# A change to a kernel

A Trainium2 kernel in Tile. Each change is traced through the code before it is run; then its result is given, and at the end why.

## The inputs

From the reference program:

~~~python
D_MODEL = 1024
BATCH = 1
SEQ = 128
DEPTH = 2
DEC_BATCH = 1
DEC_SEQ = 512
PAST_LEN = 128
GRID_W = 64
N_MIXERS = 2
N_CONV_LAYERS = (DEPTH + 1) // 2
N_SSD_LAYERS = DEPTH // 2
CONV_WIDTH = 2 * D_MODEL
CONV_K = 31
SSD_INNER = 2 * D_MODEL
SSD_HEAD_DIM = 64
SSD_HEADS = SSD_INNER // SSD_HEAD_DIM
SSD_GROUPS = 4
D_STATE = 128
SSD_CONV_K = 5
CHUNK = 128
XBC_DIM = SSD_INNER + 2 * SSD_GROUPS * D_STATE
SSD_PROJ_DIM = SSD_INNER + XBC_DIM + 2 * SSD_HEADS
EPS = 1e-6
kernel_name = 'conv_ssd_hybrid_diffusion_step'
_drawn_inputs = setup_inputs
def setup_inputs(seed: int = 0) -> dict:
    key = jax.random.key(seed)
    ks = jax.random.split(key, 32)
    f32 = jnp.float32
    nc, ns = N_CONV_LAYERS, N_SSD_LAYERS
    def nrm(k, shape, s):
        return jax.random.normal(k, shape, f32) * s
    def dt_bias(k):
        dt = jnp.exp(jax.random.uniform(k, (ns, SSD_HEADS), f32, math.log(1e-3), math.log(1e-1)))
        return dt + jnp.log(-jnp.expm1(-dt))
    state_shape = (DEC_BATCH, ns, SSD_HEADS, SSD_HEAD_DIM, D_STATE)
    return {
        'x_prompt': nrm(ks[0], (BATCH, SEQ, D_MODEL), 1.0),
        'x_sample': nrm(ks[1], (DEC_BATCH, DEC_SEQ, D_MODEL), 1.0),
        'state_fwd': nrm(ks[2], state_shape, 0.5),
        'state_bwd': nrm(ks[3], state_shape, 0.5),
        'c': nrm(ks[4], (DEC_BATCH, D_MODEL), 1.0),
        'c_ctx': nrm(ks[5], (D_MODEL,), 1.0),
        'ada_w': nrm(ks[6], (DEPTH, D_MODEL, 3 * D_MODEL), 0.5 * D_MODEL ** -0.5),
        'ada_b': nrm(ks[7], (DEPTH, 3 * D_MODEL), 0.02),
        'norm_g': 1.0 + nrm(ks[8], (DEPTH, D_MODEL), 0.1),
        'conv_w_in': nrm(ks[9], (nc, D_MODEL, 3 * CONV_WIDTH), D_MODEL ** -0.5),
        'conv_b_in': nrm(ks[10], (nc, 3 * CONV_WIDTH), 0.02),
        'conv_w_dw': nrm(ks[11], (nc, CONV_K, CONV_WIDTH), CONV_K ** -0.5),
        'conv_b_dw': nrm(ks[12], (nc, CONV_WIDTH), 0.02),
        'conv_ln_g': 1.0 + nrm(ks[13], (nc, CONV_WIDTH), 0.1),
        'conv_ln_b': nrm(ks[14], (nc, CONV_WIDTH), 0.02),
        'conv_w_out': nrm(ks[15], (nc, CONV_WIDTH, D_MODEL), CONV_WIDTH ** -0.5),
        'ssd_w_in': nrm(ks[16], (ns, D_MODEL, SSD_PROJ_DIM), D_MODEL ** -0.5),
        'ssd_w_conv': nrm(ks[17], (ns, SSD_CONV_K, XBC_DIM), SSD_CONV_K ** -0.5),
        'ssd_b_conv': nrm(ks[18], (ns, XBC_DIM), 0.02),
        'ssd_dt_bias_f': dt_bias(ks[19]),
        'ssd_dt_bias_b': dt_bias(ks[20]),
        'ssd_a_log_f': jnp.log(jax.random.uniform(ks[21], (ns, SSD_HEADS), f32, 1.0, 16.0)),
        'ssd_a_log_b': jnp.log(jax.random.uniform(ks[22], (ns, SSD_HEADS), f32, 1.0, 16.0)),
        'ssd_d': 1.0 + nrm(ks[23], (ns, SSD_HEADS), 0.1),
        'ssd_norm_g': 1.0 + nrm(ks[24], (ns, SSD_INNER), 0.1),
        'ssd_w_out': nrm(ks[25], (ns, SSD_INNER, D_MODEL), SSD_INNER ** -0.5),
        'final_norm_g': 1.0 + nrm(ks[26], (D_MODEL,), 0.1),
    }
def setup_inputs(seed=0):
    import zlib
    import numpy as np
    out = dict(_drawn_inputs(seed))
    spreads = {}
    factors = {'conv_b_in': 8.0, 'conv_b_dw': 6.715, 'conv_ln_b': 8.0, 'ssd_d': 5.682}
    for name, (base, spread) in spreads.items():
        noise = np.random.default_rng([zlib.crc32(name.encode()), seed]).standard_normal(out[name].shape)
        drawn = base * np.exp(spread * noise) if base else spread * noise
        out[name] = jnp.asarray(drawn.astype(out[name].dtype))
    for name, factor in factors.items():
        out[name] = (out[name] * factor).astype(out[name].dtype)
    return out
~~~

## The kernel

This version passes the check below. Parts that the changes do not touch are left out, as marked.

~~~python
from contextlib import ExitStack
import concourse.bass as bass
import concourse.tile as tile
from concourse import mybir
from concourse._compat import with_exitstack
F32 = mybir.dt.float32
F32R = mybir.dt.float32r
I32 = mybir.dt.int32
AF = mybir.ActivationFunctionType
ALU = mybir.AluOpType
P = 128
NT = 640
NP = 128
HN = 320
KD = 8
EPS = 1e-6
CK = 31
NH = 32
NG = 4
PW = 642
_C = {}
_n = 0
for _name, _w in (
    ("ng0", 8), ("ng1", 8), ("fg", 8), ("ada_b", 48), ("cond", 16), ("w_c", 24 * 5), ("b_c", 24),
    ("sn_g", 16), ("dtb", 1), ("alog", 1), ("sel", 2), ("eye", 128), ("d", 32),
):
    _C[_name] = (_n, _n + _w)
    _n += _w
NCST = _n
# ... lines 30 to 34 left out
def trunk(ctx: ExitStack, tc: tile.TileContext, a: dict):
    nc = tc.nc
    PSUM = bass.MemoryType.PSUM
    gp = ctx.enter_context(tc.tile_pool(name="gp", bufs=1))
    dr = ctx.enter_context(tc.tile_pool(name="dr", bufs=1, space=bass.MemoryType.DRAM))
    V, S, G, T = nc.vector, nc.scalar, nc.gpsimd, nc.tensor
    cst = gp.tile([P, NCST], F32, name="cst")
    nc.sync.dma_start(out=cst, in_=a["cst"][:, 0:NCST])
    cst0 = []
    def c(name, i=0, n=1):
        o = _C[name][0] + i
        if o >= NCST:
            return cst0[0][:, o - NCST : o - NCST + n]
        return cst[:, o : o + n]
    eye = c("eye", 0, 128)
    ones = gp.tile([P, P], F32, name="ones")
    V.memset(ones, 1.0)
    junk = gp.tile([P, 1], F32, name="junk1")
    epsb = gp.tile([P, 1], F32, name="epsb")
    V.memset(epsb, EPS)
    x = []
    for k in range(KD):
        x.append(gp.tile([P, NT], F32, name=f"x{k}"))
    def split_w(src, n, sub, pool=gp, bufs=(2, 3, 3)):
        wf = pool.tile([P, 1024], F32, tag="wf", bufs=bufs[0], name="wf")
        nc.sync.dma_start(out=wf[:, :n], in_=src)
        wh = pool.tile([P, 1024], F32R, tag="wh", bufs=bufs[1], name="wh")
        S.copy(out=wh[:, :n], in_=wf[:, :n])
        wl = pool.tile([P, 1024], F32R, tag="wl", bufs=bufs[2], name="wl")
        sub.tensor_sub(out=wl[:, :n], in0=wf[:, :n], in1=wh[:, :n].bitcast(F32))
        return wh, wl
    ap_ctx = ctx.enter_context(ExitStack())
    ap = ap_ctx.enter_context(tc.tile_pool(name="ap", bufs=1))
    scz = ap.tile([P, KD, 32], F32, name="scz")
    V.memset(scz, 0.0)
    S.activation(out=scz[:, :, 0:2], in_=c("cond", 0, 16).rearrange("p (k c) -> p k c", c=2), func=AF.Silu)
    S.activation(out=junk, in_=scz[:, 0, 0:1], func=AF.Sqrt, scale=0.0, bias=epsb)
    mod = [gp.tile([P, 12, 2, 2], F32, name=f"mod{l}") for l in range(2)]
    def shift(l, k, cd):
        return mod[l][:, k, 0, cd : cd + 1]
    def gain(l, m, cd):
        return mod[l][:, 8 + m // 2, m % 2, cd : cd + 1]
    def ada_load(l, b, wtile, nk):
        ws = []
        for k0 in range(0, KD, nk):
            w = wtile("wa")
            nc.sync.dma_start(out=w[:, 0 : nk * 256], in_=a["w_ada"][12 * l + b, :, k0 * 256 : (k0 + nk) * 256])
            ws += [w[:, k * 256 : k * 256 + 256] for k in range(nk)]
        return l, b, ws
    def ada_products(ws, ps):
        for k, w in enumerate(ws):
            q = k % 4 * 32
            T.matmul(ps[q : q + 32, 0:256], lhsT=scz[:, k, :], rhs=w, start=k < 4, stop=k >= 4)
        row = ap.tile([P, 256], F32, tag="ada_row", bufs=2, name="ada_row")
        S.copy(out=row, in_=ps[:, 0:256])
        return row
    def ada_turn(row, ps):
        for j in range(2):
            T.matmul(ps[:, 2 * j : 2 * j + 2], lhsT=row[:, j * 128 : j * 128 + 128], rhs=c("sel", 0, 2), start=True, stop=True)
    def ada_bias(l, b, ps, act=False):
        if act:
            for j in range(2):
                S.activation(out=mod[l][:, b, j], in_=ps[:, 2 * j : 2 * j + 2], func=AF.Identity, bias=c("ada_b", 24 * l + 2 * b + j))
        else:
            V.tensor_tensor(out=mod[l][:, b], in0=ps.rearrange("p (j c) -> p j c", c=2), in1=c("ada_b", 24 * l + 2 * b, 2).unsqueeze(2).broadcast_to([P, 2, 2]), op=ALU.add)
    def ada_block(l, b, ws, ps):
        ada_turn(ada_products(ws, ps), ps[:, 256:260])
        ada_bias(l, b, ps[:, 256:260])
    gsc = [gp.tile([P, KD, 2], F32, name=f"gsc{l}") for l in range(2)]
    def ada_scale(l, k):
        S.activation(out=gsc[l][:, k, :], in_=mod[l][:, k, 1], func=AF.Identity, scale=c(f"ng{l}", k), bias=c(f"ng{l}", k))
    EVEN = ((0, HN, 0), (HN, NT, 0))
    ODD = ((0, 384, 0), (384, NT, 128))
    def dense(ps, wh, wl, wcol, hi, lo, first, last, banks=EVEN):
        ws, wls = wh[:, wcol : wcol + 128], wl[:, wcol : wcol + 128]
        for n, (w, h) in enumerate(((ws, hi), (wls, hi), (ws, lo))):
            for b, (t0, t1, at) in enumerate(banks):
                T.matmul(ps[:, b, at : at + t1 - t0], lhsT=w, rhs=h[:, t0:t1], start=first and n == 0, stop=last and n == 2)
    def dense_all(ps, wh, wl, tiles, wofs, banks=EVEN):
        nk = len(tiles)
        for b, (t0, t1, at) in enumerate(banks):
            for k, (hi, lo) in enumerate(tiles):
                ws, wls = wh[:, wofs[k] : wofs[k] + 128], wl[:, wofs[k] : wofs[k] + 128]
                for n, (w, t) in enumerate(((ws, hi), (ws, lo), (wls, hi))):
                    T.matmul(ps[:, b, at : at + t1 - t0], lhsT=w, rhs=t[:, t0:t1], start=k == 0 and n == 0, stop=k == nk - 1 and n == 2)
    SEGS = ((0, slice(0, 64)), (1, slice(64, HN)))
    def halves(t):
        return t.rearrange("p (b n) -> p b n", b=2)
    def gated_residual(l, m, ps):
        for cd, sl in SEGS:
            xv = halves(x[m])[:, :, sl]
            V.scalar_tensor_tensor(out=xv, in0=ps[:, :, sl], scalar=gain(l, m, cd), in1=xv, op0=ALU.mult, op1=ALU.add)
    FIVE = tuple((ch * 128, 128) for ch in range(5))
    def column_sums(ps, tiles, parts=FIVE):
        for i, (t0, nt) in enumerate(parts):
            for n, t in enumerate(tiles):
                last = T.matmul(ps[0:nt, i : i + 1], lhsT=t[:, t0 : t0 + nt], rhs=ones[:, 0:1], start=n == 0, stop=n == len(tiles) - 1)
        return last
    def spread(ps, col, parts=FIVE):
        for i, (t0, nt) in enumerate(parts):
            last = T.matmul(ps[:, t0 : t0 + nt], lhsT=col[0:nt, i : i + 1].broadcast_to([nt, P]), rhs=eye[0:nt, 0:nt], start=True, stop=True)
        return ps[:, 0 : parts[-1][0] + parts[-1][1]], last
    QN = 160
    def quarter_sums(ps, t, first, last):
        for q in range(4):
            T.matmul(ps[q * 32 : q * 32 + 32, :], lhsT=ones[:, 0:32], rhs=t[:, q * QN : q * QN + QN], start=first, stop=last)
    def quarter_rstd(ps, n, rqt):
        r = rqt("rq")
        S.activation(out=r, in_=ps, func=AF.Sqrt, scale=1.0 / n, bias=epsb)
        V.reciprocal(out=r, in_=r)
        return r
    def quarter_spread(ps, r):
        for q in range(4):
            T.matmul(ps[:, q // 2, q % 2 * QN : q % 2 * QN + QN], lhsT=eye[:, 32 * q : 32 * q + 1].broadcast_to([P, P]), rhs=r, start=True, stop=True)
        return ps[:, :, 0:HN]
    def hbuf(name, dt=F32R):
        return gp.tile([P, NT], dt, tag="hT", bufs=16, name=name)
    def modulate(l, k, t, o, sub=V, act=False):
        hi, lo = hbuf("h_hi"), hbuf("h_lo")
        for cd, sl in SEGS:
# ... lines 155 to 162 left out
        sub.tensor_sub(out=lo, in0=o, in1=hi.bitcast(F32))
        return hi, lo
    def keep_order(begun):
        prev = {}
        for ins in nc.cur_bb.bb.instructions[begun:]:
            e = str(ins.engine)
            if e in prev:
                tc.add_manual_dep(ins, prev[e], mybir.DependencyInfo(mybir.DependencyClass.NoSync, mybir.DependencyReason.DATA), reason="order")
            prev[e] = ins.name
    first = {}
    h = []
    pa_ctx = ExitStack()
    pp = ctx.enter_context(tc.tile_pool(name="l0ps", bufs=1, space=PSUM))
    def mm(name):
        return pp.tile([P, 2, 512], F32, tag="mm", bufs=2, name=name)
    tm_ctx = ctx.enter_context(ExitStack())
    tmp = tm_ctx.enter_context(tc.tile_pool(name="tm", bufs=1))
    cst0.append(tmp.tile([P, NCST0], F32, name="cst0"))
    px_ctx = ExitStack()
    px = px_ctx.enter_context(tc.tile_pool(name="xps", bufs=1, space=PSUM))
    with tc.tile_pool(name="sp", bufs=1) as sp, tc.tile_pool(name="sps", bufs=1, space=PSUM) as sps:
        def stt(name):
            return sp.tile([P, NT], F32, tag="st", bufs=11, name=name)
        def wat(name):
            return sp.tile([P, 1024], F32, tag="wa", bufs=12, name=name)
        def ada(k):
            ada_block(*ada_load(0, k, wat, 4), sps.tile([P, 512], F32, tag="ada", bufs=2, name="ada"))
            ada_scale(0, k)
        def product(k, xr):
            h.append(modulate(0, k, xr[k], stt("modo"), V, k % 2 == 1))
            for (g, ps), (wh, wl) in zip(first, wfirst):
                dense(ps, wh, wl, k * 128, *h[k], k == 0, k == 7)
        for k in range(KD):
            nc.sync.dma_start(out=x[k], in_=a["x"][:, k, :])
        rps = px.tile([P, 2, 512], F32, tag="x", bufs=1, name="rps")
        with tc.high_priority(offset=1000):
# ... lines 199 to 202 left out
            pr0 = quarter_spread(rps, quarter_rstd(rps[:, 0, 320:480], 1024, lambda name: sp.tile([P, QN], F32, name=name)))
            rs0 = stt("rs0")
            S.copy(out=halves(rs0), in_=pr0)
        S.activation(out=junk, in_=rs0[:, 0:1], func=AF.Sigmoid)
# ... lines 207 to 210 left out
        first = [(16, mm("u16_")), (0, mm("u0_")), (17, px.tile([P, 2, 512], F32, tag="x", bufs=1, name="u17_"))]
        nc.sync.dma_start(out=cst0[0], in_=a["cst"][:, NCST : NCST + NCST0])
        xr = []
# ... lines 214 to 219 left out
    with tc.tile_pool(name="l0", bufs=1) as lp:
        def cs(name, dt=F32):
            return lp.tile([P, NT], dt, tag="cs", bufs=32, name=name)
        ssum = lp.tile([P, 2, QN], F32, name="ssum")
        LAG = 10
        Z_AT = {5: (0,), 10: (1,), 13: (2,), 14: (3, 4), 15: (5, 6)}
        Z_END = list(range(7, 16))
# ... lines 227 to 230 left out
        def z_more(n):
            for _ in range(min(n, len(Z_END))):
                z_tile(Z_END.pop(0))
        ahead = []
        def in_tile(mt):
            while len(ahead) < 2 and order:
                m = order.pop(0)
                ahead.append((m, split_w(a["w_in1"][m], 1024, G)))
            m, (wh, wl) = ahead.pop(0)
            assert m == mt
            ps = mm(f"u{mt}_")
            dense_all(ps, wh, wl, h, [k * 128 for k in range(KD)])
            return ps
        cv = [None] * 16
        eb = []
        for i in range(3):
            t = lp.tile([P, 2, 30], F32, name=f"eb{i}")
            G.memset(t, 0.0)
            eb.append(t)
        def sigmoid(i, psg):
            sg = tmp.tile([P, NT], F32, tag="tm", bufs=2, name="sg")
            S.activation(out=halves(sg), in_=psg[:, :, 0:HN], func=AF.Sigmoid, bias=c("b_in", 16 + i))
            return sg
        def gate(i, sg, psa):
            v = tmp.tile([P, NT], F32, tag="v", bufs=4, name="v")
            V.scalar_tensor_tensor(out=halves(v), in0=psa[:, :, 0:HN], scalar=c("b_in", i), in1=halves(sg), op0=ALU.add, op1=ALU.mult)
            return i, v
        def w_dw(i, tap):
            return c("w_dw", i * CK + tap)
        def rows(t):
            return t.rearrange("p (r w) -> p r w", w=64)
        def conv(items, npool, final=False):
            order = sorted((t for t in range(CK) if t != 15), key=lambda t: -abs(t - 15))
            late, taps = order[:npool], order[npool:]
            accs = [cvp.tile([P, 1024], F32, tag="cva", bufs=2, name="cva")[:, 0:NT] for _ in items]
# ... lines 266 to 274 left out
            for (i, v), acc in zip(items, accs):
# ... lines 276 to 285 left out
                pr = lp.tile([P, 2, 15, 15], F32, tag="pr", bufs=1, name="seam")
# ... lines 287 to 292 left out
                for tap in late:
                    d = tap - 15
                    lo, hi = max(0, -d), min(64, 64 - d)
                    tp = lp.tile([P, 10, 52], F32, tag="tp", bufs=3, name="tp")
# ... lines 297 to 306 left out
        def ln_sums(i, ps):
            sq = tmp.tile([P, NT], F32, tag="tm", bufs=2, name="sq")
            S.activation(out=sq, in_=cv[i], func=AF.Square)
            for t, s in ((cv[i], 0), (sq, QN)):
                quarter_sums(ps[:, s : s + QN], t, True, True)
            if i:
                V.tensor_add(out=ssum, in0=ssum, in1=ps[:, 0 : 2 * QN].rearrange("p (a n) -> p a n", a=2))
            else:
                V.tensor_copy(out=ssum, in_=ps[:, 0 : 2 * QN].rearrange("p (a n) -> p a n", a=2))
        sz = [None] * 16
        def side(i):
            ps = mm("side")
            row = None
            if loaded:
                l, b, ws = loaded.pop(0)
                row = ada_products(ws, ps[:, 0, :])
            if i >= 0:
                ln_sums(i, ps[:, 1, :])
            if late:
                loaded.append(ada_load(*late.pop(0), cst_w, 2))
            return row and (l, b, row)
        def turned(sd, ps):
            if sd:
                l, b, row = sd
                ada_turn(row, ps[:, 0, HN : HN + 4])
                return lambda: ada_bias(l, b, ps[:, 0, HN : HN + 4])
            return lambda: None
        def gated(i):
            psg = in_tile(16 + i)
            sg = sigmoid(i, psg)
            sd = side(i - 6)
            psa = in_tile(i)
            bias = turned(sd, psa)
            item = gate(i, sg, psa)
            bias()
            return item
        def z_tile(j):
            ps = in_tile(32 + j)
            sz[j] = cs(f"sz{j}")
            S.activation(out=halves(sz[j]), in_=ps[:, :, 0:HN], func=AF.Silu, bias=c("b_in", 32 + j))
        def cst_w(name):
            return cs(name)
# ... lines 349 to 352 left out
        cvp = pa_ctx.enter_context(tc.tile_pool(name="cvps", bufs=1, space=PSUM))
# ... lines 354 to 371 left out
        def w_out1(depth):
            while len(wahead) < depth and worder:
                wahead.append(split_w(*worder.pop(0), G if len(worder) > 21 else V))
        def w_next():
            w_out1(2)
            return wahead.pop(0)
        z_more(1)
        pst = cvp.tile([P, 1024], F32, tag="cva", bufs=2, name="pst").rearrange("p (a n) -> p a n", a=2)
        for i in range(LAG, 16):
            sq = tmp.tile([P, NT], F32, tag="tm", bufs=2, name="sq")
# ... lines 382 to 387 left out
        mr = lp.tile([P, 2, QN], F32, name="mr")
        todo = []
        def then(ins):
            if todo:
                tc.add_manual_dep(ins.ins, todo[-1].ins.name, mybir.DependencyInfo(mybir.DependencyClass.NoSync, mybir.DependencyReason.DATA), reason="order")
            todo.append(ins)
        with tc.high_priority(offset=1000):
# ... lines 395 to 397 left out
            msq = lp.tile([P, QN], F32, name="msq")
# ... lines 399 to 403 left out
            mu = tmp.tile([P, NT], F32, tag="tm", bufs=2, name="mu")
            rl = tmp.tile([P, NT], F32, tag="tm", bufs=2, name="rl")
            pmr = [cvp.tile([P, 1024], F32, tag="cva", bufs=2, name="pmr").rearrange("p (b n) -> p b n", b=2) for _ in range(2)]
# ... lines 407 to 412 left out
        def normalise(i):
            t = cvp.tile([P, 1024], F32, tag="cva", bufs=2, name="cn")[:, 0:NT]
            then(V.tensor_sub(out=t, in0=cv[i], in1=mu))
            then(V.tensor_mul(out=t, in0=t, in1=rl))
            S.activation(out=t, in_=t, func=AF.Silu, scale=c("ln_g", i), bias=c("ln_b", i))
            scaled.append(t)
        def gate_z(i):
            then(V.tensor_mul(out=sz[i], in0=scaled[i], in1=sz[i]))
            hi = cs("y_hi", F32R) if i < 9 else hbuf("y_hi")
            S.copy(out=hi, in_=sz[i])
            lo = cs("y_lo", F32R)
            G.tensor_sub(out=lo, in0=sz[i], in1=hi.bitcast(F32))
            yh.append(hi)
            yl.append(lo)
        for i in range(17):
# ... lines 428 to 433 left out
            if i:
                gate_z(i - 1)
        S.activation(out=junk, in_=yh[15][:, 0:1].bitcast(F32), func=AF.Sqrt, scale=0.0, bias=epsb)
        def mo(name):
            return cvp.tile([P, 1024], F32, tag="cva", bufs=2, name=name).rearrange("p (b n) -> p b n", b=2)
        for k in range(KD):
            ada_scale(1, k)
        sqs = []
        for pi, (m0, nm) in enumerate(((0, 3), (3, 3), (6, 2))):
            if pi != 1:
                loaded += [ada_load(1, 8 + pi + b, cst_w if pi else lambda name: hbuf(name, F32), 2) for b in range(2)]
            pss = [(mm if pi == 0 and j < 2 or pi and j else mo)(f"o{m0 + j}_") for j in range(nm)]
            for kp in range(8):
                wh, wl = w_next()
# ... lines 448 to 451 left out
            for j in range(nm):
# ... lines 453 to 460 left out
                else:
                    sqs.append(sq)
        wfirst = [split_w(a["w_dt"], 1024, V), split_w(a["w_xbc"][0], 1024, V)]
        pgs = []
        def gates(n):
            for _ in range(n):
                if not pgs or len(pgs[-1][1]) == 2:
                    pgs.append((mo("ada"), []))
                l, b, ws = loaded.pop(0)
                pgs[-1][1].append((l, b, ada_products(ws, pgs[-1][0][:, len(pgs[-1][1]), :])))
        rps = mm("rps")
        gates(2)
        quarter_sums(rps[:, 0, HN : HN + QN], acc, True, False)
        for n, sq in enumerate(sqs):
            quarter_sums(rps[:, 0, HN : HN + QN], sq, False, n == 1)
        gates(2)
        rs1 = quarter_spread(rps, quarter_rstd(rps[:, 0, HN : HN + QN], 1024, lambda name: lp.tile([P, QN], F32, name=name)))
        for ps, blocks in pgs:
            for n, (l, b, row) in enumerate(blocks):
                ada_turn(row, ps[:, n, 256:260])
                ada_bias(l, b, ps[:, n, 256:260])
        first = [mm("dt"), mm("xs")]
        h = []
        xr = []
        for k in range(KD):
            xr.append(cs("xr"))
            V.tensor_mul(out=halves(xr[k]), in0=halves(x[k]), in1=rs1)
            h.append(modulate(1, k, xr[k], cs("modo"), V, k % 2 == 1))
            for ps, (wh, wl) in zip(first, wfirst):
                dense(ps, wh, wl, k * 128, *h[k], k == 0, k == 7, ODD)
    tm_ctx.close()
    ap_ctx.close()
    l1_ctx = ctx.enter_context(ExitStack())
    lp = l1_ctx.enter_context(tc.tile_pool(name="l1", bufs=1))
    if True:
        def t2k(name):
            return lp.tile([P, 656], F32, tag="xs", bufs=3, name=name)
        def tnt(name):
            return t2k(name)[:, 0:NT]
        def in_tile(name, src):
            ps = mm(name)
            wh, wl = split_w(src, 1024, V)
            dense_all(ps, wh, wl, h, [k * 128 for k in range(KD)], ODD)
            return ps
        up = []
        for i in range(2):
            t = lp.tile([P, 646], F32, name=f"up{i}")
# ... lines 508 to 512 left out
        def evacuate(ps):
            u = up[nup[0] % 2]
            nup[0] += 1
            S.copy(out=u[:, 2:130], in_=ps[:, 0, 0:NP])
            S.copy(out=halves(u[:, 132:644]), in_=ps[:, :, 128:384])
            return u
        msk = lp.tile([P, P], I32, name="msk")
        nc.sync.dma_start(out=msk, in_=a["msk"])
        colt = [lp.tile([P, 5, P], F32, name=f"cols{n}") for n in (1, 2)]
        cols1, cols2 = ([t[:, ch, :] for ch in range(5)] for t in colt)
        decb = lp.tile([P, P, 3], F32, name="decb")
        acd = dr.tile([P, 384], F32, name="acd")
        decd = dr.tile([P, 3], F32, name="decd")
        def at(back, ch, h):
            return 64 * back + 32 * (ch // 3) + h, ch % 3 * 128
        def tr(name):
            return lp.tile([P, NT], F32, tag="yhl", bufs=8, name=name)[:, 0:384]
        def chunks(t):
            return t.rearrange("p (c l) -> p c l", l=128)
        xr, rp, e, q, t, u, v, one = (tr(n) for n in ("xr", "rp", "e", "q", "t", "u", "v", "one"))
        G.memset(xr, 0.0)
        G.memset(one, 1.0)
        G.memset(chunks(one)[0:64, :, 0:1], 0.0)
        G.memset(chunks(one)[64:128, :, 127:128], 0.0)
        an = lp.tile([P, 1], F32, name="an")
        S.activation(out=an, in_=c("alog"), func=AF.Exp)
        pdt = first[0]
        for r in (0, 64):
            S.activation(out=xr[r : r + 32, :], in_=pdt[r : r + 32, 0, 0:384], func=AF.Identity, bias=c("dtb")[r : r + 32, :])
            V.tensor_scalar(out=xr[r + 32 : r + 64, 0:256], in0=pdt[r + 32 : r + 64, 1, 128:384], scalar1=c("dtb")[r + 32 : r + 64, :], scalar2=None, op0=ALU.add)
        first[1] = evacuate(first[1])
        pa_ctx.close()
        pq = ctx.enter_context(tc.tile_pool(name="l1ps", bufs=1, space=PSUM))
        V.scalar_tensor_tensor(out=e, in0=xr, scalar=-1.0, in1=xr, op0=ALU.mult, op1=ALU.min)
        S.activation(out=e, in_=e, func=AF.Exp)
        V.tensor_scalar(out=rp, in0=xr, scalar1=0.0, scalar2=None, op0=ALU.max)
        S.activation(out=v, in_=rp, func=AF.Exp, scale=-1.0)
        V.tensor_scalar(out=q, in0=e, scalar1=2.0, scalar2=None, op0=ALU.add)
        V.reciprocal(out=q, in_=q)
        V.tensor_mul(out=t, in0=e, in1=q)
        V.tensor_mul(out=t, in0=t, in1=t)
        V.tensor_scalar(out=u, in0=t, scalar1=1.0 / 17, scalar2=None, op0=ALU.mult)
        for n in (15, 13, 11, 9, 7, 5, 3):
            V.scalar_tensor_tensor(out=u, in0=u, scalar=1.0 / n, in1=t, op0=ALU.add, op1=ALU.mult)
        V.tensor_scalar(out=u, in0=u, scalar1=1.0, scalar2=2.0, op0=ALU.add, op1=ALU.mult)
        V.tensor_mul(out=q, in0=q, in1=u)
        V.tensor_mul(out=v, in0=v, in1=q)
        V.tensor_add(out=v, in0=v, in1=rp)
        S.activation(out=v, in_=v, func=AF.Ln)
        V.tensor_mul(out=e, in0=e, in1=q)
        V.tensor_add(out=e, in0=e, in1=rp)
        V.tensor_scalar(out=q, in0=e, scalar1=an, scalar2=-1.0, op0=ALU.mult, op1=ALU.mult)
        ac = rp
        V.tensor_tensor_scan(out=ac[0:64, :], data0=one[0:64, :], data1=q[0:64, :], initial=0.0, op0=ALU.mult, op1=ALU.add)
        V.tensor_tensor_scan(out=ac[64:128, ::-1], data0=one[64:128, ::-1], data1=q[64:128, ::-1], initial=0.0, op0=ALU.mult, op1=ALU.add)
        nc.sync.dma_start(out=acd, in_=ac)
        V.tensor_sub(out=chunks(t)[0:64], in0=chunks(ac)[0:64, :, 127:128].broadcast_to([64, 3, 128]), in1=chunks(ac)[0:64])
        V.tensor_sub(out=chunks(t)[64:128], in0=chunks(ac)[64:128, :, 0:1].broadcast_to([64, 3, 128]), in1=chunks(ac)[64:128])
        V.scalar_tensor_tensor(out=v, in0=xr, scalar=0.0, in1=v, op0=ALU.min, op1=ALU.add)
        V.tensor_sub(out=v, in0=ac, in1=v)
        ea = u
        S.activation(out=ea, in_=ac, func=AF.Exp)
        S.activation(out=t, in_=t, func=AF.Exp)
        V.tensor_mul(out=t, in0=t, in1=e)
        de = lp.tile([P, 3], F32, name="de")
        V.tensor_copy(out=de[0:64, :], in_=chunks(ea)[0:64, :, 127])
        V.tensor_copy(out=de[64:128, :], in_=chunks(ea)[64:128, :, 0])
        nc.sync.dma_start(out=decd, in_=de)
        nc.sync.dma_start(out=decb, in_=decd.unsqueeze(0).broadcast_to([P, P, 3]))
        for n, z in enumerate((v, ea, t, e)):
            pt = pq.tile([P, 512], F32, tag="b", bufs=3, name="pt")
            for ch in range(3):
                T.transpose(pt[:, ch * 128 : ch * 128 + 128], z[:, ch * 128 : ch * 128 + 128], eye)
            pv = pt[:, 0:384].rearrange("p (c d b h) -> p c d b h", c=3, d=2, b=2)
            cv_ = colt[n // 2][:, :, 64 * (n % 2) : 64 * (n % 2) + 64].rearrange("p c (d h) -> p c d h", d=2)
            S.copy(out=cv_[:, 0:3], in_=pv[:, :, :, 0, :])
            V.tensor_copy(out=cv_[:, 3:5], in_=pv[:, 0:2, :, 1, :])
        def xbc(name, j, tag, bufs):
            u = evacuate(in_tile(name, a["w_xbc"][j])) if j else first.pop()
            acc = lp.tile([P, PW], F32, tag=tag, bufs=bufs, name=name)
            S.activation(out=acc, in_=u[:, 0:PW], func=AF.Identity, scale=c("w_c", j * 5), bias=c("b_c", j))
            for d in range(1, 5):
                V.scalar_tensor_tensor(out=acc, in0=u[:, d : d + PW], scalar=c("w_c", j * 5 + d), in1=acc, op0=ALU.mult, op1=ALU.add)
            silu[name] = S.activation(out=acc, in_=acc, func=AF.Silu)
            return acc
        silu = {}
        def cofs(ch):
            return 0 if ch == 0 else 2 + ch * 128
        D8 = lambda ap: ap.rearrange("p (h q) -> p h q", h=8)
        def bc64(cols, o):
            return cols[:, o : o + 8].unsqueeze(2).broadcast_to([P, 8, 64])
        grp = {}
        def to_tokens(src, dst):
            for c0, c1 in ((1, 5), (0, 1)):
                pt = pq.tile([P, 512], F32, tag="tr", bufs=1, name="ptx")
                for ch in range(c0, c1):
                    T.transpose(pt[:, (ch - c0) * 128 : (ch - c0) * 128 + 128], src[:, cofs(ch) : cofs(ch) + 128], eye)
                S.copy(out=dst[:, c0:c1, :], in_=pt[:, 0 : (c1 - c0) * 128].rearrange("p (c n) -> p c n", n=128))
        def phase_x(g):
            xt = lp.tile([P, 5, 512], F32, tag="xt", bufs=2, name="xt")
            grp[g] = dict(xt=[xt[:, ch, :] for ch in range(5)])
            for j in range(4):
                xs = xbc("xs", 4 * g + j, "xs", 3)
                to_tokens(xs, xt[:, :, j * 128 : j * 128 + 128])
                yield
        def phase_bc(g):
            B = xbc("B", 16 + g, "bc", 2)
            Bt = lp.tile([P, 5, 128], F32, tag="Bt", bufs=1, name="Bt")
            to_tokens(B, Bt)
            yield
            C = xbc("C", 20 + g, "bc", 2)
            grp[g].update(B=B, Bt=Bt, C=C, silu=silu["C"])
            yield
        last_spread = {}
        def phase_z(g):
            zt = grp[g]["zt"] = lp.tile([P, 4, NT], F32, tag="zs", bufs=1, name="zs")
            for j in range(4):
                with ExitStack() as hold:
                    if g and j == 2:
                        hold.enter_context(tc.issue_after(last_spread[g - 1].ins))
                    ps = in_tile("pz", a["w_z"][4 * g + j])
                zh = halves(zt[:, j])
                S.activation(out=zh[:, :, 64:HN], in_=ps[:, :, 128:384], func=AF.Silu)
                S.activation(out=zh[:, :, 0:64], in_=ps[:, 0, 0:NP].rearrange("p (b n) -> p b n", b=2), func=AF.Silu)
                yield
        def phase_b(g):
# ... lines 639 to 641 left out
            for st, key, c0 in ((sf, "st_f", 1), (sb, "st_b", 4)):
                st[c0] = lp.tile([P, 512], F32, tag="st", bufs=6, name=f"{key}{c0}")
                nc.sync.dma_start(out=st[c0], in_=a[key][g])
            def chunk_state(ch, back):
                xw = lp.tile([P, 512], F32, tag="xw", bufs=2, name="xw")
                G.tensor_mul(out=D8(xw), in0=D8(xt[ch]), in1=bc64(cols2[ch], 32 * back + o8))
                ps = pq.tile([P, 512], F32, tag="b", bufs=3, name="pst")
                T.matmul(ps, lhsT=Bt[:, ch, :], rhs=xw, start=True, stop=True)
                return ps
            def chain(step, back):
                st = sb if back else sf
                ch = 4 - step if back else 1 + step
                nx = ch - 1 if back else ch + 1
                ps = chunk_state(ch, back)
                st[nx] = lp.tile([P, 512], F32, tag="st", bufs=6, name="stn")
                r, col = at(back, ch, o8)
                dec = decb[:, r : r + 8, col // 128].unsqueeze(2).broadcast_to([P, 8, 64])
                G.tensor_mul(out=D8(st[nx]), in0=D8(st[ch]), in1=dec)
                V.tensor_add(out=st[nx], in0=st[nx], in1=ps)
            def spare(name):
                return pq.tile([P, 512], F32, tag="b", bufs=3, name=name) if g < 3 else pq.tile([P, 512], F32, tag="tr", bufs=1, name=name)
            def final_prompt(back):
                ps = chunk_state(0, back)
                o = lp.tile([P, 512], F32, tag="st", bufs=6, name="stp")
                S.copy(out=o, in_=ps)
                nc.sync.dma_start(out=a["o_st"][back, g], in_=o)
            def decays(ch):
                gfs = []
                for hq in range(2):
                    gf = lp.tile([P, 512], F32, tag="gf", bufs=5, name="gf").rearrange("p (h n) -> p h n", h=4)
                    gb = lp.tile([P, 512], F32, tag="gf", bufs=5, name="gb").rearrange("p (h n) -> p h n", h=4)
                    for back, gt in enumerate((gf, gb)):
                        o = 32 * back + o8 + 4 * hq
                        r, col = at(back, ch, o8 + 4 * hq)
                        nc.sync.dma_start(out=gt, in_=acd[r : r + 4, col : col + 128].unsqueeze(0).broadcast_to([P, 4, 128]))
                        G.tensor_sub(out=gt, in0=gt, in1=cols1[ch][:, o : o + 4].unsqueeze(2).broadcast_to([P, 4, 128]))
                    V.copy_predicated(out=gf, mask=msk.unsqueeze(1).broadcast_to([P, 4, 128]), data=gb)
                    with ExitStack() as hold:
                        if True:
                            hold.enter_context(tc.issue_after(grp[g]["silu"].ins))
                        S.activation(out=gf, in_=gf, func=AF.Exp)
                    gfs.append(gf)
                return gfs
            def chunk_y(ch, gfs):
                l0 = cofs(ch)
                pcb = pq.tile([P, 512], F32, tag="b", bufs=3, name="pcb")
                T.matmul(pcb[:, 0:128], lhsT=B[:, l0 : l0 + 128], rhs=C[:, l0 : l0 + 128], start=True, stop=True)
                for gf in gfs:
                    V.tensor_mul(out=gf, in0=gf, in1=pcb[:, 0:128].unsqueeze(1).broadcast_to([P, 4, 128]))
                cbd = lp.tile([P, 1], F32, tag="cbd", bufs=2, name="cbd")
                V.scalar_tensor_tensor(out=pcb[:, 128:256], in0=pcb[:, 0:128], scalar=1.0, in1=eye, op0=ALU.mult, op1=ALU.mult, accum_out=cbd)
                co = lp.tile([P, 8], F32, tag="co", bufs=2, name="co")
                V.scalar_tensor_tensor(out=co, in0=cols2[ch][:, 96 + o8 : 104 + o8], scalar=cbd, in1=c("d", o8, 8), op0=ALU.mult, op1=ALU.add)
                y = lp.tile([P, 512], F32, tag="y", bufs=2, name="y")
                G.tensor_mul(out=D8(y), in0=D8(xt[ch]), in1=co.unsqueeze(2).broadcast_to([P, 8, 64]))
                if ch:
                    for st, o in ((sf, 64 + o8), (sb, 96 + o8)):
                        po = pq.tile([P, 512], F32, tag="b", bufs=3, name="po")
                        T.matmul(po, lhsT=C[:, l0 : l0 + 128], rhs=st[ch], start=True, stop=True)
                        yo = lp.tile([P, 512], F32, tag="yo", bufs=2, name="yo")
                        V.tensor_mul(out=D8(yo), in0=D8(po), in1=bc64(cols1[ch], o))
                        G.tensor_add(out=y, in0=y, in1=yo)
                py = pq.tile([P, 512], F32, tag="b", bufs=3, name="py")
# ... lines 705 to 707 left out
                yt = lp.tile([P, 512], F32, tag="yo", bufs=2, name="yt")
                S.copy(out=yt, in_=py)
                pt = spare("pty")
                for j in range(4):
                    T.transpose(pt[:, j * 128 : j * 128 + 128], y[:, j * 128 : j * 128 + 128], eye)
                V.tensor_add(out=yt, in0=yt, in1=pt)
                zt = grp[g]["zt"]
                if ch:
# ... lines 716 to 729 left out
            for j in range(4):
                for lst in (yh, yl):
                    lst.append(lp.tile([P, NT], F32R, tag="yhl", bufs=8, name="yhl") if g < 3 else hbuf("yhl"))
            def normalised(sides):
# ... lines 734 to 736 left out
                for j in range(4):
                    sqs = []
                    for b in sides:
                        sqs.append(lp.tile([P, 512], F32, tag="xw", bufs=2, name="ysq"))
# ... lines 741 to 745 left out
                r = lp.tile([P, QN], F32, tag="rq", bufs=1, name="rq")[rows]
                S.activation(out=r, in_=sums[rows], func=AF.Sqrt, scale=1.0 / 512, bias=epsb[rows])
                V.reciprocal(out=r, in_=r)
                for b in sides:
                    for q in (2 * b, 2 * b + 1):
                        last_spread[g] = T.matmul(ps[b][:, q % 2 * QN : q % 2 * QN + QN], lhsT=eye[rows, 32 * q : 32 * q + 1].broadcast_to([rows.stop - rows.start, P]), rhs=r, start=True, stop=True)
                for j in range(4):
                    t = zt[:, j]
                    for b in sides:
                        sl = slice(b * HN, b * HN + HN)
                        V.scalar_tensor_tensor(out=t[:, sl], in0=t[:, sl], scalar=c("sn_g", 4 * g + j), in1=ps[b][:, 0:HN], op0=ALU.mult, op1=ALU.mult)
                    S.copy(out=yh[j][:, tok], in_=t[:, tok])
                    V.tensor_sub(out=yl[j][:, tok], in0=t[:, tok], in1=yh[j][:, tok].bitcast(F32))
                    yield
            order = (4, 3, 2, 1, 0) if g < 3 else (4, 3, 0, 2, 1)
            gfs = decays(order[0])
            for n, ch in enumerate(order):
                if n < 3:
                    chain(n, 1)
# ... lines 765 to 774 left out
        def out2(g):
            yh, yl = grp[g]["yh"], grp[g]["yl"]
            for mp in range(4):
                wh, wl = split_w(a["w_out2"][g, mp], 1024, G)
                for j in range(2):
                    ps = mm("o2")
                    dense_all(ps, wh, wl, list(zip(yh, yl)), [k * 256 + j * 128 for k in range(4)])
                    gated_residual(1, 2 * mp + j, ps)
                yield
        AHEAD = 1000
        PRE = True
        def rest(*gens):
            for g in gens:
                for _ in g:
                    pass
        rest(phase_x(0))
        for g in range(NG):
            rest(phase_bc(g))
            rest(phase_z(g))
            if g:
                rest(out2(g - 1))
            with tc.high_priority(offset=AHEAD):
                rest(phase_b(g))
            if g < 3:
                rest(phase_x(g + 1))
        yh, yl = grp[3]["yh"], grp[3]["yl"]
        w = {}
        for mp in range(4):
            if mp < 3:
                wh, wl = split_w(a["w_out2"][3, mp], 1024, V)
                for k in range(4):
                    w[k, mp] = wh[:, k * 256 : k * 256 + 256], wl[:, k * 256 : k * 256 + 256]
                continue
            wf = gp.tile([P, 1024], F32, tag="wf", bufs=2, name="wf")
            nc.sync.dma_start(out=wf, in_=a["w_out2"][3, mp])
            for kp in range(2):
                wh, wl = hbuf("wh3")[:, 0:512], hbuf("wl3")[:, 0:512]
                S.copy(out=wh, in_=wf[:, kp * 512 : kp * 512 + 512])
                V.tensor_sub(out=wl, in0=wf[:, kp * 512 : kp * 512 + 512], in1=wh.bitcast(F32))
                for k in range(2):
                    w[2 * kp + k, mp] = wh[:, k * 256 : k * 256 + 256], wl[:, k * 256 : k * 256 + 256]
        parts = ((0, 128), (128, 128), (256, 64))
        for b in (1, 0):
            tok = slice(b * HN, b * HN + HN)
            acc = lp.tile([P, HN], F32, tag="xs", bufs=3, name="acc")
            for m in range(KD):
                ps = mm("o2")[:, 0, 0:HN]
                for k in range(4):
                    wh, wl = (z[:, m % 2 * 128 : m % 2 * 128 + 128] for z in w[k, m // 2])
                    for n, (wt, t) in enumerate(((wh, yh[k]), (wh, yl[k]), (wl, yh[k]))):
                        T.matmul(ps, lhsT=wt, rhs=t[:, tok], start=k == 0 and n == 0, stop=k == 3 and n == 2)
                for cd, sl in SEGS:
                    xv = x[m][:, tok][:, sl]
                    V.scalar_tensor_tensor(out=xv, in0=ps[:, sl], scalar=gain(1, m, cd), in1=xv, op0=ALU.mult, op1=ALU.add)
                if m == 0:
                    S.activation(out=acc, in_=x[m][:, tok], func=AF.Square)
                else:
                    sq = lp.tile([P, HN], F32, tag="xs", bufs=3, name="sq")
# ... lines 833 to 835 left out
            ps = pq.tile([P, 512], F32, tag="b", bufs=3, name="rps")
            column_sums(ps[:, 384:387], [acc, sq], parts)
            rc = gp.tile([P, 5], F32, tag="rc", bufs=1, name="rc")
            for p, cols in ((P, slice(0, 2)), (64, slice(2, 3))):
                S.activation(out=rc[0:p, cols], in_=ps[0:p, 384:387][:, cols], func=AF.Sqrt, scale=1.0 / 1024, bias=epsb[0:p])
                V.reciprocal(out=rc[0:p, cols], in_=rc[0:p, cols])
            rs, _ = spread(ps, rc, parts)
            for k in range(KD):
                o = lp.tile([P, 512], F32, tag="st", bufs=6, name="fo")[:, 0:HN]
                V.scalar_tensor_tensor(out=o, in0=x[k][:, tok], scalar=c("fg", k), in1=rs, op0=ALU.mult, op1=ALU.mult)
                nc.sync.dma_start(out=a["o_y"][:, k, tok], in_=o)
def layout(inp):
    import numpy as np
# ... lines 849 to 857 left out
    wo = f["conv_w_out"][0].reshape(8, 2, P, 1024)
    for i, (m0, nm) in enumerate(((0, 3), (3, 3), (6, 2))):
        z[f"w_out1_{i}"] = con(wo[:, :, :, m0 * 128 : (m0 + nm) * 128].transpose(0, 2, 1, 3)).reshape(8, P, 2 * nm * 128)
    wi = f["ssd_w_in"][0]
    z["w_xbc"] = con(wi[:, 2048:5120].reshape(KD, P, 24, 128).transpose(2, 1, 0, 3)).reshape(24, P, 1024)
    z["w_z"] = con(wi[:, 0:2048].reshape(KD, P, 16, 128).transpose(2, 1, 0, 3)).reshape(16, P, 1024)
    def rows4(v):
        return np.concatenate([v[0:32], v[0:32], v[32:64], v[32:64]])
# ... lines 866 to 871 left out
    def put(name, arr):
        lo, hi = _C[name]
        cs[: arr.shape[0], lo:hi] = arr
    def cols(v):
        return v.reshape(-1, P).T
# ... lines 877 to 900 left out
OUTS = {"o_y": (P, KD, NT), "o_st": (2, NG, P, 512)}
def unlayout(o_y, o_st):
    import numpy as np
    y = np.ascontiguousarray(o_y.transpose(2, 1, 0)).reshape(2, HN, 1024)
    st = np.ascontiguousarray(o_st.reshape(2, NG, P, 8, 64).transpose(0, 1, 3, 4, 2)).reshape(2, 1, 1, NH, 64, 128)
    return (
        np.ascontiguousarray(y[:, :64]).reshape(1, NP, 1024),
        np.ascontiguousarray(y[:, 64:]).reshape(1, NT - NP, 1024),
        st[0],
        st[1],
    )
def kernel(**inputs):
# ... lines 913 to 917 left out
    for n, v in arrays.items():
        aps[n] = nc.dram_tensor(n, v.shape, mybir.dt.from_np(v.dtype), kind="ExternalInput").ap()
    for n, s in OUTS.items():
        aps[n] = nc.dram_tensor(n, s, F32, kind="ExternalOutput").ap()
# ... lines 922 to 926 left out
~~~

## The check

Each version is built for the chip and then run in the instruction-level simulator with its race detector on. The run must end, and the outputs must be finite and agree with the reference within bounds. A version can fail by a data race, a semaphore race, a deadlock, NaN or inf, wrong values, a read of memory that it has not written, or a refusal by the build. The simulator fills memory that was never written with NaN and refuses most reads of bytes that still belong to an earlier tile. Tile gives a tile its slot at its first write; tiles of one tag take their slots in the order in which the code first writes them, while other ready work may be reordered; a deadlock over slots is found when the kernel is built.

## Change 1, to the kernel above

~~~diff
--- before.py
+++ after.py
@@ -13,6 +13,7 @@
 NP = 128
 HN = 320
 KD = 8
+WB, GF = (2, 2, 3), 7
 EPS = 1e-6
 CK = 31
 NH = 32
@@ -55,7 +56,10 @@
     x = []
     for k in range(KD):
         x.append(gp.tile([P, NT], F32, name=f"x{k}"))
-    def split_w(src, n, sub, pool=gp, bufs=(2, 3, 3)):
+    wp_ctx = ctx.enter_context(ExitStack())
+    wp = [wp_ctx.enter_context(tc.tile_pool(name="wp", bufs=1)), (2, 3, 3)]
+    def split_w(src, n, sub, pool=None, bufs=None):
+        pool, bufs = pool or wp[0], bufs or wp[1]
         wf = pool.tile([P, 1024], F32, tag="wf", bufs=bufs[0], name="wf")
         nc.sync.dma_start(out=wf[:, :n], in_=src)
         wh = pool.tile([P, 1024], F32R, tag="wh", bufs=bufs[1], name="wh")
@@ -490,8 +494,10 @@
                 dense(ps, wh, wl, k * 128, *h[k], k == 0, k == 7, ODD)
     tm_ctx.close()
     ap_ctx.close()
+    wp_ctx.close()
     l1_ctx = ctx.enter_context(ExitStack())
     lp = l1_ctx.enter_context(tc.tile_pool(name="l1", bufs=1))
+    wp[:] = lp, WB
     if True:
         def t2k(name):
             return lp.tile([P, 656], F32, tag="xs", bufs=3, name=name)
@@ -534,59 +540,61 @@
         G.memset(one, 1.0)
         G.memset(chunks(one)[0:64, :, 0:1], 0.0)
         G.memset(chunks(one)[64:128, :, 127:128], 0.0)
-        an = lp.tile([P, 1], F32, name="an")
-        S.activation(out=an, in_=c("alog"), func=AF.Exp)
-        pdt = first[0]
-        for r in (0, 64):
-            S.activation(out=xr[r : r + 32, :], in_=pdt[r : r + 32, 0, 0:384], func=AF.Identity, bias=c("dtb")[r : r + 32, :])
-            V.tensor_scalar(out=xr[r + 32 : r + 64, 0:256], in0=pdt[r + 32 : r + 64, 1, 128:384], scalar1=c("dtb")[r + 32 : r + 64, :], scalar2=None, op0=ALU.add)
+        with tc.high_priority(offset=1000):
+            an = lp.tile([P, 1], F32, name="an")
+            S.activation(out=an, in_=c("alog"), func=AF.Exp)
+            pdt = first[0]
+            for r in (0, 64):
+                S.activation(out=xr[r : r + 32, :], in_=pdt[r : r + 32, 0, 0:384], func=AF.Identity, bias=c("dtb")[r : r + 32, :])
+                V.tensor_scalar(out=xr[r + 32 : r + 64, 0:256], in0=pdt[r + 32 : r + 64, 1, 128:384], scalar1=c("dtb")[r + 32 : r + 64, :], scalar2=None, op0=ALU.add)
         first[1] = evacuate(first[1])
         pa_ctx.close()
         pq = ctx.enter_context(tc.tile_pool(name="l1ps", bufs=1, space=PSUM))
-        V.scalar_tensor_tensor(out=e, in0=xr, scalar=-1.0, in1=xr, op0=ALU.mult, op1=ALU.min)
-        S.activation(out=e, in_=e, func=AF.Exp)
-        V.tensor_scalar(out=rp, in0=xr, scalar1=0.0, scalar2=None, op0=ALU.max)
-        S.activation(out=v, in_=rp, func=AF.Exp, scale=-1.0)
-        V.tensor_scalar(out=q, in0=e, scalar1=2.0, scalar2=None, op0=ALU.add)
-        V.reciprocal(out=q, in_=q)
-        V.tensor_mul(out=t, in0=e, in1=q)
-        V.tensor_mul(out=t, in0=t, in1=t)
-        V.tensor_scalar(out=u, in0=t, scalar1=1.0 / 17, scalar2=None, op0=ALU.mult)
-        for n in (15, 13, 11, 9, 7, 5, 3):
-            V.scalar_tensor_tensor(out=u, in0=u, scalar=1.0 / n, in1=t, op0=ALU.add, op1=ALU.mult)
-        V.tensor_scalar(out=u, in0=u, scalar1=1.0, scalar2=2.0, op0=ALU.add, op1=ALU.mult)
-        V.tensor_mul(out=q, in0=q, in1=u)
-        V.tensor_mul(out=v, in0=v, in1=q)
-        V.tensor_add(out=v, in0=v, in1=rp)
-        S.activation(out=v, in_=v, func=AF.Ln)
-        V.tensor_mul(out=e, in0=e, in1=q)
-        V.tensor_add(out=e, in0=e, in1=rp)
-        V.tensor_scalar(out=q, in0=e, scalar1=an, scalar2=-1.0, op0=ALU.mult, op1=ALU.mult)
-        ac = rp
-        V.tensor_tensor_scan(out=ac[0:64, :], data0=one[0:64, :], data1=q[0:64, :], initial=0.0, op0=ALU.mult, op1=ALU.add)
-        V.tensor_tensor_scan(out=ac[64:128, ::-1], data0=one[64:128, ::-1], data1=q[64:128, ::-1], initial=0.0, op0=ALU.mult, op1=ALU.add)
-        nc.sync.dma_start(out=acd, in_=ac)
-        V.tensor_sub(out=chunks(t)[0:64], in0=chunks(ac)[0:64, :, 127:128].broadcast_to([64, 3, 128]), in1=chunks(ac)[0:64])
-        V.tensor_sub(out=chunks(t)[64:128], in0=chunks(ac)[64:128, :, 0:1].broadcast_to([64, 3, 128]), in1=chunks(ac)[64:128])
-        V.scalar_tensor_tensor(out=v, in0=xr, scalar=0.0, in1=v, op0=ALU.min, op1=ALU.add)
-        V.tensor_sub(out=v, in0=ac, in1=v)
-        ea = u
-        S.activation(out=ea, in_=ac, func=AF.Exp)
-        S.activation(out=t, in_=t, func=AF.Exp)
-        V.tensor_mul(out=t, in0=t, in1=e)
-        de = lp.tile([P, 3], F32, name="de")
-        V.tensor_copy(out=de[0:64, :], in_=chunks(ea)[0:64, :, 127])
-        V.tensor_copy(out=de[64:128, :], in_=chunks(ea)[64:128, :, 0])
-        nc.sync.dma_start(out=decd, in_=de)
-        nc.sync.dma_start(out=decb, in_=decd.unsqueeze(0).broadcast_to([P, P, 3]))
-        for n, z in enumerate((v, ea, t, e)):
-            pt = pq.tile([P, 512], F32, tag="b", bufs=3, name="pt")
-            for ch in range(3):
-                T.transpose(pt[:, ch * 128 : ch * 128 + 128], z[:, ch * 128 : ch * 128 + 128], eye)
-            pv = pt[:, 0:384].rearrange("p (c d b h) -> p c d b h", c=3, d=2, b=2)
-            cv_ = colt[n // 2][:, :, 64 * (n % 2) : 64 * (n % 2) + 64].rearrange("p c (d h) -> p c d h", d=2)
-            S.copy(out=cv_[:, 0:3], in_=pv[:, :, :, 0, :])
-            V.tensor_copy(out=cv_[:, 3:5], in_=pv[:, 0:2, :, 1, :])
+        with tc.high_priority(offset=1000):
+            V.scalar_tensor_tensor(out=e, in0=xr, scalar=-1.0, in1=xr, op0=ALU.mult, op1=ALU.min)
+            S.activation(out=e, in_=e, func=AF.Exp)
+            V.tensor_scalar(out=rp, in0=xr, scalar1=0.0, scalar2=None, op0=ALU.max)
+            S.activation(out=v, in_=rp, func=AF.Exp, scale=-1.0)
+            V.tensor_scalar(out=q, in0=e, scalar1=2.0, scalar2=None, op0=ALU.add)
+            V.reciprocal(out=q, in_=q)
+            V.tensor_mul(out=t, in0=e, in1=q)
+            V.tensor_mul(out=t, in0=t, in1=t)
+            V.tensor_scalar(out=u, in0=t, scalar1=1.0 / 17, scalar2=None, op0=ALU.mult)
+            for n in (15, 13, 11, 9, 7, 5, 3):
+                V.scalar_tensor_tensor(out=u, in0=u, scalar=1.0 / n, in1=t, op0=ALU.add, op1=ALU.mult)
+            V.tensor_scalar(out=u, in0=u, scalar1=1.0, scalar2=2.0, op0=ALU.add, op1=ALU.mult)
+            V.tensor_mul(out=q, in0=q, in1=u)
+            V.tensor_mul(out=v, in0=v, in1=q)
+            V.tensor_add(out=v, in0=v, in1=rp)
+            S.activation(out=v, in_=v, func=AF.Ln)
+            V.tensor_mul(out=e, in0=e, in1=q)
+            V.tensor_add(out=e, in0=e, in1=rp)
+            V.tensor_scalar(out=q, in0=e, scalar1=an, scalar2=-1.0, op0=ALU.mult, op1=ALU.mult)
+            ac = rp
+            V.tensor_tensor_scan(out=ac[0:64, :], data0=one[0:64, :], data1=q[0:64, :], initial=0.0, op0=ALU.mult, op1=ALU.add)
+            V.tensor_tensor_scan(out=ac[64:128, ::-1], data0=one[64:128, ::-1], data1=q[64:128, ::-1], initial=0.0, op0=ALU.mult, op1=ALU.add)
+            nc.sync.dma_start(out=acd, in_=ac)
+            V.tensor_sub(out=chunks(t)[0:64], in0=chunks(ac)[0:64, :, 127:128].broadcast_to([64, 3, 128]), in1=chunks(ac)[0:64])
+            V.tensor_sub(out=chunks(t)[64:128], in0=chunks(ac)[64:128, :, 0:1].broadcast_to([64, 3, 128]), in1=chunks(ac)[64:128])
+            V.scalar_tensor_tensor(out=v, in0=xr, scalar=0.0, in1=v, op0=ALU.min, op1=ALU.add)
+            V.tensor_sub(out=v, in0=ac, in1=v)
+            ea = u
+            S.activation(out=ea, in_=ac, func=AF.Exp)
+            S.activation(out=t, in_=t, func=AF.Exp)
+            V.tensor_mul(out=t, in0=t, in1=e)
+            de = lp.tile([P, 3], F32, name="de")
+            V.tensor_copy(out=de[0:64, :], in_=chunks(ea)[0:64, :, 127])
+            V.tensor_copy(out=de[64:128, :], in_=chunks(ea)[64:128, :, 0])
+            nc.sync.dma_start(out=decd, in_=de)
+            nc.sync.dma_start(out=decb, in_=decd.unsqueeze(0).broadcast_to([P, P, 3]))
+            for n, z in enumerate((v, ea, t, e)):
+                pt = pq.tile([P, 512], F32, tag="b", bufs=3, name="pt")
+                for ch in range(3):
+                    T.transpose(pt[:, ch * 128 : ch * 128 + 128], z[:, ch * 128 : ch * 128 + 128], eye)
+                pv = pt[:, 0:384].rearrange("p (c d b h) -> p c d b h", c=3, d=2, b=2)
+                cv_ = colt[n // 2][:, :, 64 * (n % 2) : 64 * (n % 2) + 64].rearrange("p c (d h) -> p c d h", d=2)
+                S.copy(out=cv_[:, 0:3], in_=pv[:, :, :, 0, :])
+                V.tensor_copy(out=cv_[:, 3:5], in_=pv[:, 0:2, :, 1, :])
         def xbc(name, j, tag, bufs):
             u = evacuate(in_tile(name, a["w_xbc"][j])) if j else first.pop()
             acc = lp.tile([P, PW], F32, tag=tag, bufs=bufs, name=name)
@@ -668,8 +676,8 @@
             def decays(ch):
                 gfs = []
                 for hq in range(2):
-                    gf = lp.tile([P, 512], F32, tag="gf", bufs=5, name="gf").rearrange("p (h n) -> p h n", h=4)
-                    gb = lp.tile([P, 512], F32, tag="gf", bufs=5, name="gb").rearrange("p (h n) -> p h n", h=4)
+                    gf = lp.tile([P, 512], F32, tag="gf", bufs=GF, name="gf").rearrange("p (h n) -> p h n", h=4)
+                    gb = lp.tile([P, 512], F32, tag="gf", bufs=GF, name="gb").rearrange("p (h n) -> p h n", h=4)
                     for back, gt in enumerate((gf, gb)):
                         o = 32 * back + o8 + 4 * hq
                         r, col = at(back, ch, o8 + 4 * hq)
@@ -805,7 +813,7 @@
                 for k in range(4):
                     w[k, mp] = wh[:, k * 256 : k * 256 + 256], wl[:, k * 256 : k * 256 + 256]
                 continue
-            wf = gp.tile([P, 1024], F32, tag="wf", bufs=2, name="wf")
+            wf = lp.tile([P, 1024], F32, tag="wf", bufs=wp[1][0], name="wf")
             nc.sync.dma_start(out=wf, in_=a["w_out2"][3, mp])
             for kp in range(2):
                 wh, wl = hbuf("wh3")[:, 0:512], hbuf("wl3")[:, 0:512]
~~~

### Trace

1. The diff, hunk by hunk.
- Hunk 1 adds the constants `WB, GF = (2, 2, 3), 7`.
- Hunk 2 opens a new SBUF pool `wp` with counts (2, 3, 3). `split_w` takes its pool and counts for tags `wf`, `wh`, `wl` from the list `wp` in place of `gp`.
- Hunk 3 closes `wp_ctx` after `ap_ctx` and sets `wp[:] = lp, WB`. Layer 1 then has `wf` 2, `wh` 2 (was 3), `wl` 3, all in `lp`.
- Hunk 4 wraps the `dt` block in two `tc.high_priority(offset=1000)` blocks. It touches, among others, `an`, `de`, the eight `yhl` tiles, `acd`, `decd`, `decb`, `colt`, the PSUM tile `first[0]` and PSUM tag `b`.
- Hunk 5 raises tag `gf` from 5 to 7 slots.
- Hunk 6 moves the last `wf` to `lp` with `bufs=wp[1][0]`, which is 2.

2. Pool nesting. Does `wp` close out of order? It opens before `ap` and `tm`. The closes run `tm_ctx.close()`, `ap_ctx.close()`, `wp_ctx.close()`, the reverse order, so the nesting holds.

3. Readers of `wp` tiles after the close. The last `wp` tiles are `wfirst = [split_w(a["w_dt"], ...), split_w(a["w_xbc"][0], ...)]`. They are read by `dense(ps, wh, wl, k * 128, ...)` for k = 0..7, all traced before `tm_ctx.close()`. Two pairs are live together against 3 slots each of `wh` and `wl`. For `j = 0`, `xbc` takes `first.pop()`, the evacuated `u`, and needs no weight. Layer 0 keeps (2, 3, 3), so its three first products and its `ahead` depth of 2 see the same counts.

4. SBUF space. Each weight tile is 1024 × 4 = 4 KiB per partition. Before, 8 slots (32 KiB) stood through both layers. Layer 0 still holds 32 KiB, now in `wp`. Layer 1 holds 2 + 2 + 3 = 7 slots, 28 KiB, and `gf` grows by 2 × 2 KiB = 4 KiB. The layer 1 total is 32 KiB against 32 KiB, a net change of zero. Hunk 6 was needed for this: no `wf` tag stays in `gp`.

5. Hunk 6. Tag `wf` in `lp` is declared with 2 slots by `split_w` and with `wp[1][0]` = 2 here, so the counts agree. The DMA `out=wf` writes all 1024 columns before `S.copy` and `V.tensor_sub` read `wf[:, kp * 512 : kp * 512 + 512]`.

6. Hunk 4. The instructions and operands are the same text, indented. Priority changes the order of ready work only. `xr` is set by `G.memset(xr, 0.0)` before the partial writes, and `one` by three memsets. These stay data dependencies of the raised instructions. The `pt` tiles of tag `b` (4 tiles, 3 slots) are each released by their `S.copy` and `V.tensor_copy`, which wait on nothing later in the code. No cycle arises here.

7. Hunk 5. `decays` takes 4 `gf` tiles per chunk: `gb` dies at `copy_predicated`, and `gf` lives until `chunk_y`. More slots loosen the waits. The rest of `phase_b` is partly left out.

8. Tag `wh` with 2 slots in the main loop of layer 1. `in_tile` makes one pair and consumes it at once in `dense_all`. In `out2`, each trip mp = 0..3 makes one pair and reads it for j = 0, 1. Trip 0 takes slot A, trip 1 slot B, and trip 2 waits for the matmuls of trip 0. Those matmuls need `yh`, `yl` of group g − 1 and an `mm` tile, all traced earlier in the code. Every release precedes the next demand in code order, so 2 slots only reduce prefetch.

9. Tag `wh` in the tail. The loop `for mp in range(4): if mp < 3: wh, wl = split_w(a["w_out2"][3, mp], 1024, V)` makes three pairs and stores their slices in `w[k, mp]`. The fourth goes to `hbuf`, which matches a design for exactly 3 slots. Name the tiles wh0, wh1, wh2. Do their lifetimes overlap?
- The readers are `w[k, m // 2]` inside `for b in (1, 0)` and `for m in range(KD)`.
- For b = 1: m = 0, 1 read wh0; m = 2, 3 read wh1; m = 4, 5 read wh2; m = 6, 7 read `wh3`.
- For b = 0 the same sequence repeats.
- The last reader of wh0 is therefore b = 0, m = 1, and the last reader of wh1 is b = 0, m = 3.
- The first reader of wh2 is b = 1, m = 4.
With 2 slots, `S.copy(out=wh[:, :n], ...)` for wh2 waits until wh0 is released, after the b = 0, m = 1 matmuls. `wl` has 3 slots, but wl2 reads `wh.bitcast(F32)`, so it waits as well.

10. Can reordering run the b = 0 matmuls ahead of b = 1, m = 4 and break the cycle? Data would allow it, because the two halves touch different columns of `x[m]`. The output tile does not allow it. Each trip takes `ps = mm("o2")`, tag `mm`, `bufs=2`. The code order of first writes is b = 1, m = 0..7 (tiles 0..7), then b = 0, m = 0..7 (tiles 8..15). Tiles of one tag are first written in code order.
- Tile 4 (b = 1, m = 4) is first written by the matmul with k = 0, n = 0 and `lhsT=wt`, where `wt` is a slice of wh2.
- Tiles 8 and 9 (b = 0, m = 0, 1) cannot be first written before tile 4.
- wh0 is released only after the matmuls into tile 9, and wh1 only after those into tile 11.
The cycle is: the wh2 copy waits for a `wh` slot, the slot waits for tile 9, tile 9 waits for tile 4, and tile 4 waits for the wh2 copy. No printed line breaks it. With 3 slots, as in the passing code, wh2 had its own slot once the last `in_tile` or `out2(2)` pair was released.

11. Weighing. Steps 2 to 8 close: the nesting is in order, the space is unchanged in both layers, and hunk 4 adds no operand. The one fault found is the slot cycle on `wh` in the tail, which holds on every schedule. A deadlock over slots is found when the kernel is built, so the simulator would not be reached. A refusal for space could come earlier only if the pool layout costs more than the zero net growth of step 4 shows, which ranks well below. The forecast is a deadlock reported by the build, from `WB[1] = 2` against three live `wh` tiles.

Verdict before the run: it deadlocks (chance of passing: 3 in 100).

### Result

The version deadlocked.

~~~text
DeadlockException: Deadlock detected!
Tile wh_10878 (needed by I-10879, InstTensorCopy from kernel.py::66) is waiting for a slot of tag 'wh' (without tag= or offset=, a tile's tag is its name) of pool 'l1' (bufs=2); all of that tag's slots are held by wh_10866, wh_10872.
If the tiles on a line above must be live at the same time, raise bufs= for their tag or give some of them another tag.
  line 930, in kernel: with tile.TileContext(nc, schedule_with_timeline_sim=True) as tc:
~~~

## Trying a fix

Step 9 found it: `wh_10878` is wh2, and `wh_10866`, `wh_10872` are wh0 and wh1, holding both slots of tag `wh` in pool `l1`. The third pair needs another place; spare `hT` slots keep `WB`, `GF` and the space unchanged.

~~~diff
--- before.py
+++ after.py
@@ -809,5 +809,5 @@
         w = {}
         for mp in range(4):
-            if mp < 3:
+            if mp < 2:
                 wh, wl = split_w(a["w_out2"][3, mp], 1024, V)
                 for k in range(4):
~~~

Only wh0 and wh1 then stay live in tag `wh`, with 2 slots. Trips mp = 2 and 3 take four half tiles each from `hT`; with the eight `yhl` tiles of group 3 that makes 16 of 16 slots, once `phase_z(3)` has released `h`. Each `wf` is drained by its own copies, and no byte is added. The risk is a holder of `hT` in a left-out line, since no slot is spare; the printed code shows none. Chance of passing: 91 in 100.

The patched version passed the check.

The run confirms that the slot cycle is gone and that the `hT` slots suffice, which the forecast could judge only from printed lines; the patched version was not run on a chip. The patch cures the fault for the check and keeps `WB` and `GF`. It gives up four `hT` slots of slack in the tail. `WB = (1, 3, 3)` is another place to mend, with the same seven weight slots and room in tag `wh` for wh0, wh1 and wh2; it was not run. No hunk was tested alone.

## Why change 1 failed

The rule is the one that the message gives: tiles of one tag that must be live together need as many slots. Tiles of one tag are also first written in code order, so no reordering of the tail frees one earlier. Before the change `wh` had three slots, exactly as many as the tail keeps in `w[k, mp]`.

On a chip. The build stops while the instructions are being ordered, so no program exists and nothing reaches a chip.

The trace in hindsight. Steps 9 and 10 decided it, and both hold. Step 7 rested partly on left-out lines of `phase_b`, and step 3's count for layer 0 on a first `wfirst` that is left out. The patched version keeps every hunk of the change, which settles the space doubt of steps 4 and 11 and shows that the pool nesting, the raised priorities and `GF` = 7 pass together. No second fault showed.

To carry over. When a change lowers `bufs` of a tag, count the tiles of that tag that are live together at every place that allocates it, above all where tiles are stored in a table and read again in a later loop pass. A constant such as `mp < 3` can encode the old slot count.
